# A change to a kernel

A Trainium2 kernel in Tile for eight cores. Each change is traced through the code before it is run; then its result is given, and at the end why.

## The inputs

From the reference program:

~~~python
D_MODEL = 1024
BATCH = 1
SEQ = 256
DEPTH = 2
HEAD_DIM = 64
ROPE_THETA = 10000.0
RMS_EPS = 1e-6
A_HEADS = 8
A_KV = 1
A_WINDOW = 128
A_QBLOCK = 128
B_HEADS = 8
B_KV = 2
CMP_LEN = 32
CMP_STRIDE = 16
CMP_HIDDEN = 256
SLC_LEN = 64
SLC_TOPN = 8
WIN_LEN = 512
B_QBLOCK = 128
FORCE_BONUS = 1e4
C_HEADS = 16
MOBA_BLOCK = 256
MOBA_TOPK = 3
C_QBLOCK = 32
A_QW = A_HEADS * HEAD_DIM
A_KVW = A_KV * HEAD_DIM
B_QW = B_HEADS * HEAD_DIM
B_KVW = B_KV * HEAD_DIM
B_GATEW = 3 * B_HEADS
C_W = C_HEADS * HEAD_DIM
EVEN_SIZES = (A_QW, A_KVW, A_KVW, A_QW, B_QW, B_KVW, B_KVW, B_KVW, B_KVW, B_KVW, B_KVW, B_GATEW, B_QW)
EVEN_WIDTH = A_QW + 2 * A_KVW + A_QW + B_QW + 6 * B_KVW + B_GATEW + B_QW
EVEN_OUT = A_QW + B_QW
ODD_SIZES = (C_W, C_W, C_W, C_W)
ODD_WIDTH = 4 * C_W
N_EVEN = (DEPTH + 1) // 2
N_ODD = DEPTH // 2
kernel_name = "hybrid_swa_nsa_moba_adaln_trunk"
_drawn_inputs = setup_float32
def setup_float32(seed: int = 0) -> dict:
    key = jax.random.key(0)
    ks = jax.random.split(key, 20)
    nrm = lambda k, shape, sc: jax.random.normal(k, shape, jnp.float32) * sc
    d = D_MODEL
    fl = CMP_LEN * HEAD_DIM
    return {
        "x": nrm(ks[0], (BATCH, SEQ, d), 1.0),
        "c": nrm(ks[1], (BATCH, d), 1.0),
        "w_ada": nrm(ks[2], (DEPTH, d, 3 * d), 0.5 * d ** -0.5),
        "b_ada": nrm(ks[3], (DEPTH, 3 * d), 0.01),
        "norm_g": 1.0 + nrm(ks[4], (DEPTH, d), 0.02),
        "w_in_even": nrm(ks[5], (N_EVEN, d, EVEN_WIDTH), d ** -0.5),
        "a_sinks": nrm(ks[6], (N_EVEN, A_HEADS), 0.5),
        "cmp_pe_k": nrm(ks[7], (N_EVEN, CMP_LEN, HEAD_DIM), 0.1),
        "cmp_w1_k": nrm(ks[8], (N_EVEN, fl, CMP_HIDDEN), fl ** -0.5),
        "cmp_w2_k": nrm(ks[9], (N_EVEN, CMP_HIDDEN, HEAD_DIM), CMP_HIDDEN ** -0.5),
        "cmp_pe_v": nrm(ks[10], (N_EVEN, CMP_LEN, HEAD_DIM), 0.1),
        "cmp_w1_v": nrm(ks[11], (N_EVEN, fl, CMP_HIDDEN), fl ** -0.5),
        "cmp_w2_v": nrm(ks[12], (N_EVEN, CMP_HIDDEN, HEAD_DIM), CMP_HIDDEN ** -0.5),
        "w_out_even": nrm(ks[13], (N_EVEN, EVEN_OUT, d), EVEN_OUT ** -0.5),
        "w_in_odd": nrm(ks[14], (N_ODD, d, ODD_WIDTH), d ** -0.5),
        "w_out_odd": nrm(ks[15], (N_ODD, C_W, d), C_W ** -0.5),
        "final_g": 1.0 + nrm(ks[16], (d,), 0.02),
    }
def setup_float32(seed=0):
    import zlib
    import numpy as np
    out = dict(_drawn_inputs(seed))
    spreads = {}
    factors = {'b_ada': 8.0,
     'norm_g': 8.0,
     'a_sinks': 8.0,
     'cmp_pe_k': 8.0,
     'cmp_w1_k': 4.694,
     'cmp_w2_k': 4.795,
     'cmp_pe_v': 8.0,
     'final_g': 2.865}
    for name, (base, spread) in spreads.items():
        noise = np.random.default_rng([zlib.crc32(name.encode()), seed]).standard_normal(out[name].shape)
        drawn = base * np.exp(spread * noise) if base else spread * noise
        out[name] = __import__('jax').numpy.asarray(drawn.astype(out[name].dtype))
    for name, factor in factors.items():
        out[name] = (out[name] * factor).astype(out[name].dtype)
    return out
def setup_inputs():
    return {k: jnp.asarray(v).astype(jnp.bfloat16) for k, v in setup_float32(0).items()}
~~~

## The kernel

This version passes the check below. Parts that the changes do not touch are left out, as marked.

~~~python
import numpy as np
import ml_dtypes
from concourse import mybir
import concourse.bass as bass
DT = mybir.dt
F32, F16, BF = DT.float32, DT.float16, DT.bfloat16
ALU = mybir.AluOpType
ACTF = mybir.ActivationFunctionType
AX = mybir.AxisListType
GROUPS = [list(range(8))]
NEG = -1e30
EPS = 1e-6
def _run(chains):
    heap = [(t, n, g) for n, (t, g) in enumerate(chains)]
    while heap:
        heap.sort(key=lambda e: (e[0], e[1]))
        t, n, g = heap.pop(0)
        try:
            heap.append((t + next(g), n, g))
        except StopIteration:
            pass
def input_shard_spec():
    cores = ("core_a", "core_b", "hbm")
    return {
        "w_ada": (None, None, cores),
        "b_ada": (None, cores),
        "w_out_even": (None, None, cores),
# ... lines 28 to 35 left out
def _tables():
    inv = np.float32(10000.0) ** (-np.arange(0, 64, 2, dtype=np.float32) / np.float32(64))
    ang = np.arange(256, dtype=np.float32)[:, None] * inv[None, :]
    cos, sin = np.cos(ang), np.sin(ang)
    c2 = np.concatenate([cos, cos], 1).reshape(2, 128, 64).transpose(1, 0, 2)
    s2 = np.concatenate([-sin, sin], 1).reshape(2, 128, 64).transpose(1, 0, 2)
    rope = np.ascontiguousarray(np.stack([c2, s2], 1).reshape(128, 256)).astype(np.float32)
    a = np.arange(128)
    diag = np.where(a[None, :] <= a[:, None], 0.0, NEG)
    prev = np.where(a[None, :] > a[:, None], 0.0, NEG)
    t = np.arange(256)
    ok = (t[:, None] >= 16 * np.arange(15)[None, :] + 31).reshape(2, 128, 15).transpose(1, 0, 2)
    m01 = ok.astype(np.float32).reshape(128, 30)
    f = np.concatenate([np.eye(128), m01], 1).astype(np.float32)
    mbf = np.concatenate(
        [prev, diag, diag, np.where(ok, 0.0, NEG).reshape(128, 30)], 1
    ).astype(ml_dtypes.bfloat16)
    return rope, np.ascontiguousarray(f), np.ascontiguousarray(mbf), np.eye(128).astype(ml_dtypes.bfloat16)
def kernel(tc, ins, outs):
    nc = tc.nc
# ... lines 56 to 59 left out
    btab = nc.inline_tensor(bnp, name="btab")
    itab = nc.inline_tensor(inp, name="itab")
    pid = nc.sync.partition_id()
    pidv = nc.vector.partition_id()
    pidt = nc.tensor.partition_id()
    with tc.sbuf_pool(name="sb", bufs=1) as sb, \
# ... lines 66 to 70 left out
        def S(shape, dt, name):
            return sb.tile(shape, dt, name=name)
        def bank(pool, dt, name):
            n = 512 if dt == F32 else 1024
            tag = {id(pp): "pp", id(pt): "pt", id(pq): "pq"}[id(pool)]
            return pool.tile([128, n], dt, name=name, tag=tag)
        V, A, P, T = nc.vector, nc.scalar, nc.gpsimd, nc.tensor
        warm = pw.tile([128, 512], F32, name="warm")
        wsrc = S([128, 512], BF, "wsrc")
        V.memset(wsrc[:], 0.0)
        tanh0 = S([128, 1], F32, "tanh0")
        def heat(n):
            for _ in range(n):
                T.matmul(warm[:], wsrc[:, 0:128], wsrc[:], start=True, stop=True)
        SYNC = mybir.DependencyInfo(mybir.DependencyClass.Sync, mybir.DependencyReason.SCHED_ONLY)
        gate = {}
        def gated(key, eng, fn):
            gate.setdefault(key, []).append((eng, fn))
        def release(key):
            trig = cc.last_trigger
            for eng, fn in gate.pop(key, []):
                o, i_ = fn()
                d = eng.dma_start(out=o, in_=i_)
                tc.add_manual_dep(d.ins, trig.ins.name, SYNC, reason="loads behind the exchange")
        sy = nc.sync
        c_sb = S([128, 8], BF, "c_sb")
        sy.dma_start(out=c_sb[:], in_=ins["c"][0, :].rearrange("(p k) -> p k", k=8))
        x_sb = S([128, 2, 1024], BF, "x_sb")
        for i in range(2):
            nc.scalar.dma_start(out=x_sb[:, i, :], in_=ins["x"][0, 128 * i:128 * i + 128, :])
        A.activation(tanh0[:], wsrc[:, 0:1], ACTF.Tanh)
        wada = [S([128, 8, 384], BF, f"wada{l}") for l in range(2)]
        def adasrc(l, h):
            return (wada[l][:, 4 * h:4 * h + 4, :],
                    ins["w_ada"][l, :, :].rearrange("(p k) c -> p k c", k=8)[:, 4 * h:4 * h + 4, :])
        idb = S([128, 128], BF, "idb")
        P.dma_start(out=idb[:], in_=itab[:, :])
        for h in range(2):
            o, i_ = adasrc(0, h)
            sy.dma_start(out=o, in_=i_)
        rw = S([54, 128], BF, "rw")
        P.dma_start(out=rw[0:16, :], in_=ins["norm_g"].rearrange("l (k p) -> (l k) p", p=128))
        P.dma_start(out=rw[16:22, :], in_=ins["b_ada"].rearrange("l (j p) -> (l j) p", p=128))
        w0 = S([128, 8, 387], BF, "w0")
        we = ins["w_in_even"]
        j4 = pid % 4
# ... lines 117 to 119 left out
        def w0src(pos, n, off):
            return (w0[:, :, pos:pos + n], we[0, :, bass.ds(off, n)].rearrange("(k p) c -> p k c", p=128))
# ... lines 122 to 136 left out
        bt = S([128, bnp.shape[1]], BF, "bt")
# ... lines 138 to 140 left out
        snk = S([128, 1], BF, "snk")
        gated("E0", sy, lambda: (snk[:], ins["a_sinks"][0, :].partition_broadcast(128)))
        ft = S([128, fnp.shape[1]], F32, "ft")
# ... lines 144 to 147 left out
        def w1src(j):
            return (w1[:, :, j, :], ins["w_in_odd"][0, :, bass.ds(pid * 128 + 1024 * j, 128)].rearrange("(k p) c -> p k c", p=128))
        for j in range(4):
            gated("EK" if j < 2 else "EC", sy, lambda j=j: w1src(j))
        gated("EC", sy, lambda: (wo0[0:64, :, :], weo[0, 512:1024, :].rearrange("(r p) c -> p r c", p=64)))
        gated("EC", sy, lambda: (wo0[64:128, :, :], weo[0, 0:512, :].rearrange("(r p) c -> p r c", p=64)))
        wo1 = S([128, 8, 128], BF, "wo1")
        gated("EC", sy, lambda: (wo1[:], ins["w_out_odd"][0, :, :].rearrange("(r p) c -> p r c", p=128)))
        fg = S([128, 128], BF, "fg")
        gated("EC", sy, lambda: (fg[:], ins["final_g"][:].partition_broadcast(128)))
        rope = rp[:].rearrange("p (t r d) -> p t r d", t=2, r=2)
        idf = ft[:, 0:128]
        m01 = ft[:, 128:158]
        mprev, mdiag, mdiag2 = bt[:, 0:128], bt[:, 128:256], bt[:, 128:384]
        mcmp = bt[:, 384:414]
        def rtab(t, i, u, a=0, b=64):
            return rope[:, t, i, a:b].unsqueeze(1).broadcast_to([128, u, b - a])
        idh = S([128, 128], F16, "idh")
        V.tensor_copy(idh[:], idb[:])
        onesb = S([128, 1], BF, "onesb")
        P.memset(onesb[:], 1.0)
        onesf = S([128, 128], F32, "onesf")
        P.memset(onesf[:], 1.0)
        def rsqrt(y, ss, n):
            m = wk.tile([128, 1], F32, name="rq_m" + n)
            h = wk.tile([128, 1], DT.int32, name="rq_h" + n)
            u = wk.tile([128, 1], F32, name="rq_u" + n)
            w = wk.tile([128, 1], F32, name="rq_w" + n)
            V.tensor_scalar(m[:], ss, 0.25, 256.0 * EPS, ALU.mult, ALU.add)
            yield 200
            V.tensor_scalar(h[:], m[:].bitcast(DT.int32), 1, None, ALU.logical_shift_right)
            yield 200
            V.tensor_scalar(u[:].bitcast(DT.int32), h[:], -1, 0x5F3759DF, ALU.mult, ALU.add)
            yield 200
            V.scalar_tensor_tensor(w[:], u[:], m[:], u[:], ALU.mult, ALU.mult)
            yield 200
            V.scalar_tensor_tensor(u[:], w[:], -3.0, u[:], ALU.add, ALU.mult)
            yield 200
            V.scalar_tensor_tensor(w[:], u[:], m[:], u[:], ALU.mult, ALU.mult)
            yield 200
            V.scalar_tensor_tensor(y, w[:], -12.0, u[:], ALU.add, ALU.mult)
            yield 200
        e0s = S([128, 3], F32, "e0s")
        e0 = S([128, 8, 3], F32, "e0")
        f0s = S([128, 3], F32, "f0s")
        f0 = S([128, 8, 3], F32, "f0")
        eks = [S([128, 194], F16, f"eks{i}") for i in range(2)]
        ek = [S([128, 8, 194], F16, f"ek{i}") for i in range(2)]
        ecs = S([64, 79], F32, "ecs")
        ec = S([64, 8, 79], F32, "ec")
        e1s = [S([128, 128], F16, f"e1s{i}") for i in range(2)]
        e1 = [S([128, 8, 128], F16, f"e1{i}") for i in range(2)]
        e2s = [S([128, 128], F16, f"e2s{i}") for i in range(2)]
# ... lines 201 to 205 left out
        e4s = [S([128, 65], F32, f"e4s{i}") for i in range(2)]
        e4 = [S([128, 8, 65], F32, f"e4{i}") for i in range(2)]
        P.memset(ecs[:], 0.0)
        for i in range(2):
            P.memset(eks[i][:, 192:194], 1.0)
        g4 = S([128, 2, 4], F32, "g4")
        P.memset(g4[:], 1.0)
        va1 = S([128, 2, 2, 65], F16, "va1")
        P.memset(va1[:, :, :, 64:65], 1.0)
        qp = S([128, 2, 2, 128], F16, "qp")
        P.memset(qp[:], 0.0)
        vca = S([15, 65], F16, "vca")
        P.memset(vca[:, 64:65], 1.0)
        E = mybir.EngineType
        bufs = [e0, f0, ec] + ek + e1 + e2 + es + e3 + e4
        with tc.collective(replica_groups=GROUPS, sems=len(bufs), shared_outs=[b[:] for b in bufs]) as cc, \
             tc.manual_schedule(engines={E.PE, E.DVE, E.Activation, E.Pool}):
            sems = list(cc.sems)
            def gather(dst, src, pat="R p f -> S p R f"):
                s = sems.pop(0)
                n = cc.remote_dma_broadcast_einops(dst[:], src[:], remote_sem=s, repeat=pat)
                cc.wait_inc(s, n, acquire=[dst[:]])
            ct = S([128, 8], F32, "ct")
            A.activation(ct[:], c_sb[:], ACTF.Tanh, scale=0.5)
            V.tensor_scalar(ct[:], ct[:], 0.5, 0.5, ALU.mult, ALU.add)
            cf = S([128, 8], F32, "cf")
            V.tensor_tensor(cf[:], c_sb[:], ct[:], ALU.mult)
# ... lines 233 to 250 left out
            def ada(l, dst):
                ps = bank(pp if l else pq, F32, f"ada{l}")
                for k in range(8):
                    for j in range(3):
                        T.matmul(ps[:, 2 * j:2 * j + 2], wada[l][:, k, 128 * j:128 * j + 128], ch[:, k, :],
                                 start=k == 0 and j == 0, stop=k == 7, skip_group_check=True)
                pv = ps[:, 0:6].rearrange("p (j t) -> p j t", t=2)
                tm = S([128, 3], F32, f"adat{l}")
                V.tensor_tensor(tm[:], pv[:, :, 0], rc[:, 16 + 3 * l:19 + 3 * l], ALU.add)
                V.tensor_tensor(dst[:], pv[:, :, 1], tm[:], ALU.add)
            ada(0, e0s)
            gather(e0, e0s)
            release("E0")
            heat(4)
            ssx = S([128, 2], F32, "ssx")
            rs0 = S([128, 2], F32, "rs0")
            sq = S([128, 2, 1024], BF, "sq")
            for i in range(2):
                A.activation(sq[:, i, :], x_sb[:, i, :], ACTF.Square, accum_out=ssx[:, i:i + 1])
            _run([(50 * i, rsqrt(rs0[:, i:i + 1], ssx[:, i:i + 1], f"x{i}")) for i in range(2)])
            e0f = e0[:].rearrange("p r j -> p (r j)")
            sh0 = S([128, 8], F16, "sh0")
            G0 = S([128, 3, 8], F32, "G0")
            V.scalar_tensor_tensor(G0[:, 0, :], e0f[:, 8:16], 1.0, rc[:, 0:8], ALU.add, ALU.mult)
            V.tensor_copy(sh0[:], e0f[:, 0:8])
            V.tensor_scalar(G0[:, 1, :].bitcast(DT.int32), G0[:, 0, :].bitcast(DT.int32), -0x200000, None, ALU.bitwise_and)
            V.tensor_tensor(G0[:, 2, :], G0[:, 0, :], G0[:, 1, :], ALU.subtract)
            hh = S([128, 8, 256], F16, "hh")
            hl = S([128, 8, 256], F16, "hl")
            for k in range(8):
                V.tensor_scalar(hh[:, k, :], xt[:, k, :], G0[:, 1, k:k + 1], None, ALU.mult)
                if k in (0, 2, 4, 6):
                    A.activation(hl[:, k, :], xt[:, k, :], ACTF.Copy, scale=G0[:, 2, k:k + 1])
                elif k in (3, 7):
                    P.tensor_scalar(hl[:, k, :], xt[:, k, :], G0[:, 2, k:k + 1], None, ALU.mult)
                else:
                    V.tensor_scalar(hl[:, k, :], xt[:, k, :], G0[:, 2, k:k + 1], None, ALU.mult)
            swb = S([128, 387], F32, "swb")
            swp = bank(pq, F32, "swp")
            for k in range(8):
                T.matmul(swp[:, 0:256], sh0[:, k:k + 1].broadcast_to([128, 128]), w0[:, k, 0:256], start=k == 0, stop=k == 7)
            pk = bank(pp, F32, "pk")
            pqq = bank(pp, F32, "pqq")
            pz = bank(pp, F32, "pz")
            def proj(p, lo, hi):
                n = hi - lo
                first = True
                for k in range(8):
                    for i in range(2):
                        for h in (hh, hl):
                            T.matmul(p[:, n * i:n * i + n], h[:, k, 128 * i:128 * i + 128], w0[:, k, lo:hi],
                                     start=first, stop=k == 7 and h is hl, skip_group_check=True)
                            first = False
            proj(pk, 0, 128)
            A.copy(swb[:, 0:256], swp[:, 0:256])
            proj(pqq, 128, 256)
            prk = S([128, 2, 128], F32, "prk")
            for i in range(2):
                V.scalar_tensor_tensor(prk[:, i, :], pk[:, 128 * i:128 * i + 128], rs0[:, i:i + 1], swb[:, 0:128], ALU.mult, ALU.add)
            t1 = S([128, 2, 64], F32, "k1")
            t2 = S([128, 2, 64], F32, "k2")
            rr = S([128, 2, 64], F32, "kr")
            skk = S([128, 2, 128], F16, "skk")
            V.tensor_tensor(t2[:, :, 0:32], prk[:, :, 32:64], rope[:, 1, :, 0:32], ALU.mult)
            P.tensor_tensor(t1[:], prk[:, :, 0:64], rope[:, 0], ALU.mult)
            V.tensor_tensor(t2[:, :, 32:64], prk[:, :, 0:32], rope[:, 1, :, 32:64], ALU.mult)
            V.tensor_tensor(rr[:], t1[:], t2[:], ALU.add)
            for i in range(2):
                A.copy(eks[i][:, 128:192], prk[:, i, 64:128])
            V.tensor_copy(skk[:, :, 0:64], rr[:])
            V.tensor_tensor(skk[:, :, 64:128], rr[:], skk[:, :, 0:64], ALU.subtract)
            tk = bank(pt, F16, "tk")
            for i in range(2):
                T.transpose(tk[:, 128 * i:128 * i + 128], skk[:, i, :], idh[:])
            V.tensor_copy(eks[0][:, 0:128], tk[:, 0:128])
            A.copy(eks[1][:, 0:128], tk[:, 128:256])
            for i in range(2):
                gather(ek[i], eks[i])
            release("EK")
            st = S([128, 2, 2, 192], F16, "st")
            TQ = S([128, 2, 4, 128], F16, "TQ")
# ... lines 332 to 335 left out
            for i in range(2):
                q1 = wk.tile([128, 2, 64], F32, name="q1")
                q2 = wk.tile([128, 2, 64], F32, name="q2")
                qr = wk.tile([128, 2, 64], F32, name="qr")
# ... lines 340 to 347 left out
                for n, (u, o) in enumerate([(0, 0), (0, 64), (1, 0), (1, 64)]):
                    T.transpose(ps[:, 128 * n:128 * n + 128], st[:, i, u, o:o + 128], idh[:])
                A.activation(TQ[:, i].rearrange("p u d -> p (u d)"), ps[:, 0:512], ACTF.Copy, scale=0.125)
            rps2 = bank(pt, BF, "rps2")
            T.transpose(rps2[:, 0:54], rw[:], idb[0:54, 0:54])
            peT = S([128, 32], BF, "peT")
            V.tensor_copy(peT[:], rps2[:, 22:54])
            hp = bank(pq, F32, "hp")
            for n in range(2):
                for m in range(16):
                    T.matmul(hp[64 * n:64 * n + 64, 0:15], w1c[:, n, m, :],
                             peT[:, 16 * n + m:16 * n + m + 1].broadcast_to([128, 15]),
                             start=m == 0, stop=False, skip_group_check=True)
            proj(pz, 256, 387)
            swz = bank(pp, F32, "swz")
            for k in range(8):
                T.matmul(swz[:, 0:131], sh0[:, k:k + 1].broadcast_to([128, 128]), w0[:, k, 256:387], start=k == 0, stop=k == 7)
            A.copy(swb[:, 256:387], swz[:, 0:131])
            sz = S([128, 2, 2, 64], F32, "sz")
            prz = S([128, 2, 131], F32, "prz")
            ez = S([128, 2, 131], F32, "ez")
            snkf = S([128, 2], F32, "snkf")
            F = {}
            def zchain():
                V.tensor_copy(snkf[:, 0:1], snk[:])
                V.tensor_scalar(snkf[:, 1:2], snk[:], -1.0, None, ALU.mult)
                for i in range(2):
                    V.scalar_tensor_tensor(prz[:, i, :], pz[:, 131 * i:131 * i + 131], rs0[:, i:i + 1], swb[:, 256:387], ALU.mult, ALU.add)
                    yield 300
                A.activation(ez[:], prz[:], ACTF.Tanh, scale=0.5)
                yield 500
                V.tensor_scalar(ez[:], ez[:], 0.5, 0.5, ALU.mult, ALU.add)
                yield 400
                P.tensor_copy(g4[:, :, 0:3], ez[:, :, 128:131])
                P.tensor_tensor(sz[:].rearrange("p i b d -> p i (b d)"), prz[:, :, 0:128], ez[:, :, 0:128], ALU.mult)
                F["z"] = 1
                yield 1
            own = S([128, 5], F32, "own")
            gate0, gate1, G1 = own[:, 0:1], own[:, 1:2], own[:, 4:5]
            xot = S([128, 256], F32, "xot")
            shb = S([128, 512], F32, "shb")
            wog = S([128, 8, 128], F16, "wog")
            cT = S([128, 2, 128], F16, "cT")
            sv = pidv // 4 * 4
            sq4 = pidt // 4 * 4
            hu = S([128, 15], F32, "hu")
            hx = S([128, 15], F32, "hx")
            hg = S([128, 2, 15], F16, "hg")
            kcs = S([64, 79], F32, "kcs")
            kst = S([128, 15], F16, "kst")
            nmc = S([128, 2], F32, "nmc")
            pc = S([128, 30], F16, "pc")
            pcT = S([15, 256], F16, "pcT")
            dc = S([128, 2], F32, "dc")
            def cmp():
                vps = bank(pt, F16, "vps")
                for i in range(2):
                    T.transpose(vps[0:64, 128 * i:128 * i + 128],
                                ek[i][:, bass.ds(sq4 + 1, 1), 128:192].rearrange("p o f -> p (o f)"), idh[:])
                for i in range(2):
                    for e in range(2):
                        src = ek[i][0:64, bass.ds(sv + 1, 1), 0:128].rearrange("p o (s e) -> p (o s) e", e=2)[:, :, e]
                        V.tensor_copy(cT[64 * e:64 * e + 64, 0, 64 * i:64 * i + 64], src)
                for e in range(2):
# ... lines 412 to 422 left out
                yield 250
                V.scalar_tensor_tensor(hx[:], hu[:], 1.0, hp[:, 0:15], ALU.add, ALU.mult)
                yield 200
                V.tensor_scalar(hg[:, 0, :], hx[:], 0.5, None, ALU.mult)
                yield 200
                V.scalar_tensor_tensor(hg[:, 1, :], hx[:], 0.5, hg[:, 0, :], ALU.mult, ALU.subtract)
                yield 200
                kp = bank(pq, F32, "kp")
                T.matmul(kp[0:15, 64:128], hg[64:128, 0, :], w2c[64:128, :], start=True, stop=True, skip_group_check=True)
                for t in range(2):
                    T.matmul(kp[0:64, 0:15], w2c[0:64, :], hg[0:64, t, :], start=t == 0, stop=t == 1, skip_group_check=True)
                yield 300
                A.copy(ecs[0:15, 15:79], kp[0:15, 64:128])
                V.tensor_copy(ecs[:, 0:15], kp[0:64, 0:15])
                yield 200
                gather(ec, ecs)
                release("EC")
                yield 1700
                V.tensor_reduce(kcs[:], ec[:, bass.ds(sv, 4), :].rearrange("p t f -> p f t"), AX.X, ALU.add)
                yield 400
                V.tensor_copy(kst[0:64, :], kcs[:, 0:15])
                A.copy(vca[:, 0:64], kcs[0:15, 15:79])
                yield 200
                V.tensor_tensor(kst[64:128, :], kcs[:, 0:15], kst[0:64, :], ALU.subtract)
                yield 200
                sC = bank(pq, F32, "sC")
                T.matmul(sC[:, 0:30], idb[:], mcmp, start=True, stop=False, skip_group_check=True)
                for i in range(2):
                    for t in range(2):
                        T.matmul(sC[:, 15 * i:15 * i + 15], TQ[:, i, 2 + t, :], kst[:], start=False, stop=t == 1, skip_group_check=True)
                yield 400
                V.tensor_reduce(nmc[:], sC[:, 0:30].rearrange("p (i c) -> p i c", i=2), AX.X, ALU.max, negate=True)
                yield 200
                for i in range(2):
                    A.activation(pc[:, 15 * i:15 * i + 15], sC[:, 15 * i:15 * i + 15], ACTF.Exp, bias=nmc[:, i:i + 1])
                yield 350
                V.tensor_tensor(pc[:], pc[:], m01, ALU.mult)
                yield 200
                tpc = bank(pt, F16, "tpc")
                for i in range(2):
                    T.transpose(tpc[0:15, 128 * i:128 * i + 128], pc[:, 15 * i:15 * i + 15], idh[:])
                yield 250
                V.tensor_copy(pcT[:], tpc[0:15, 0:256])
                yield 300
                pvc = bank(pq, F32, "pvc")
                for i in range(2):
                    T.matmul(pvc[:, 65 * i:65 * i + 65], pcT[:, 128 * i:128 * i + 128], vca[:], start=True, stop=True, skip_group_check=True)
                yield 250
                F["pcv"] = pcv = pvc[:, 0:130].rearrange("p (i d) -> p i d", i=2)
                V.tensor_scalar(dc[:], pcv[:, :, 64], 1e-30, None, ALU.max)
                yield 200
                V.reciprocal(dc[:], dc[:])
                yield 200
                V.tensor_tensor(dc[:], dc[:], g4[:, :, 0], ALU.mult)
                F["c"] = 1
                yield 1
            def side():
                ada(1, f0s)
                yield 1500
                gather(f0, f0s)
                yield 2000
                f0f = f0[:].rearrange("p r j -> p (r j)")
                sh1 = S([128, 8], F16, "sh1")
                V.tensor_copy(sh1[:], f0f[:, 0:8])
                V.tensor_copy(own[:, 1:2], f0f[:, bass.ds(pidv + 16, 1)])
                V.tensor_copy(own[:, 2:3], f0f[:, bass.ds(pidv + 8, 1)])
                V.tensor_copy(own[:, 0:1], e0f[:, bass.ds(pidv + 16, 1)])
                V.tensor_copy(own[:, 3:4], rc[:, bass.ds(pidv + 8, 1)])
                yield 500
                V.scalar_tensor_tensor(G1, own[:, 2:3], 1.0, own[:, 3:4], ALU.add, ALU.mult)
                P.tensor_copy(xot[:], xt[:, bass.ds(nc.gpsimd.partition_id(), 1), :].rearrange("p o f -> p (o f)"))
                dg = S([128, 128], F32, "dg")
                V.tensor_scalar(dg[:], idf, gate1, None, ALU.mult)
                F["f"] = 1
                yield 1
                while "c" not in F:
                    yield 100
                yield 800
                gps = bank(pq, F32, "gps")
                T.matmul(gps[:, 0:128], onesf[:], dg[:], start=True, stop=True)
                yield 700
                gr = S([128, 128], F32, "gr")
                A.copy(gr[:], gps[:, 0:128])
                for r in range(8):
                    P.tensor_tensor(wog[:, r, :], wo1[:, r, :], gr[:], ALU.mult)
                yield 1500
                shp = bank(pq, F32, "shp")
                for k in range(8):
                    T.matmul(shp[:], sh1[:, k:k + 1].broadcast_to([128, 128]), w1[:, k].rearrange("p j c -> p (j c)"),
                             start=k == 0, stop=k == 7)
                yield 2000
                A.copy(shb[:], shp[:])
                F["shb"] = 1
            def attn0(i):
                nk = 128 * (i + 1)
                sS = bank(pp, F32, f"sS{i}")
                sv3 = sS[:, 0:2 * nk].rearrange("p (b k) -> p b k", b=2)
                first = True
                for kb in (range(i, -1, -1)):
                    o = sv3[:, :, 128 * kb:128 * kb + 128]
                    if kb == i:
                        T.matmul(o, idb[:], mdiag2, start=True, stop=False, skip_group_check=True)
                    for t in range(2):
                        T.matmul(o, TQ[:, i, 2 + t, :], ek[kb][:, bass.ds(sq4 + 2, 2), 0:128],
# ... lines 527 to 536 left out
                nm = wk.tile([128, 3], F32, name="nm")
# ... lines 538 to 540 left out
                pr = wk.tile([128, 3, 256], F16, name="pr")
                esk = wk.tile([128, 1], F32, name="esk")
# ... lines 543 to 549 left out
                pT = wk.tile([128, 6, 128], F16, name="pT")
# ... lines 551 to 571 left out
                den = wk.tile([128, 3], F32, name="den")
# ... lines 573 to 581 left out
                o3 = wk.tile([128, 3, 64], F32, name="o3")
# ... lines 583 to 589 left out
                V.scalar_tensor_tensor(o3[:, 1, :], F["pcv"][:, i, 0:64], dc[:, i:i + 1], o3[:, 1, :], ALU.mult, ALU.add)
                yield 200
                ob = wk.tile([128, 128], F16, name="ob")
# ... lines 593 to 610 left out
                sqb = wk.tile([128, 128], BF, name="sqb")
# ... lines 612 to 627 left out
            def layer1(i):
# ... lines 629 to 632 left out
                ssr = wk.tile([128, 1], F32, name="ssr")
# ... lines 634 to 640 left out
                p1 = wk.tile([128, 512], F32, name="p1")
# ... lines 642 to 644 left out
                t1 = wk.tile([128, 4, 64], F32, name="u1")
                t2 = wk.tile([128, 4, 64], F32, name="u2")
# ... lines 647 to 650 left out
                qk = wk.tile([128, 256], F16, name="qk")
# ... lines 652 to 674 left out
                nm = wk.tile([128, 2], F32, name="nm1")
                V.tensor_reduce(nm[:], s3, AX.X, ALU.max, negate=True)
                yield 400 + 250 * i
                pr = wk.tile([128, 2, 256], F16, name="pr1")
                tp = bank(pt, F16, f"tq{i}")
                pT = wk.tile([128, 4, 128], F16, name="pT1")
# ... lines 681 to 687 left out
                ez = wk.tile([128, 128], F32, name="ez1")
# ... lines 689 to 698 left out
                sz1 = wk.tile([128, 128], F32, name="sz1")
# ... lines 700 to 704 left out
                den = wk.tile([128, 2], F32, name="den1")
                V.reciprocal(den[:], pvv[:, :, 64])
                yield 200
                o1 = wk.tile([128, 2, 64], F32, name="o1")
                V.tensor_tensor(o1[:], pvv[:, :, 0:64], den[:].unsqueeze(2).broadcast_to([128, 2, 64]), ALU.mult)
                yield 300
                o2 = wk.tile([128, 128], F16, name="o2")
# ... lines 712 to 730 left out
                s2 = wk.tile([128, 128], F32, name="s2")
# ... lines 732 to 736 left out
                ssr = wk.tile([128, 1], F32, name="ssf")
                V.tensor_reduce(ssr[:], e4[i][:, :, 64], AX.X, ALU.add)
                yield 200
                rf = wk.tile([128, 1], F32, name="rf")
                yield from rsqrt(rf[:], ssr[:], "z")
                fo = S([128, 8, 128], BF, f"fo{i}")
                V.tensor_scalar(fo[:], e4[i][:, :, 0:64].bitcast(F16), rf[:], None, ALU.mult)
                sy.dma_start(out=out[0, 128 * i:128 * i + 128, :], in_=fo[:].rearrange("p r c -> p (r c)"))
            _run([(0, zchain()), (0, side()), (2500, cmp()), (2600, attn0(0)), (3500, attn0(1))])
~~~

## The check

Each version is built for the chip and then run in the instruction-level simulator with its race detector on. The run must end, and the outputs must be finite and agree with the reference within bounds. A version can fail by a data race, a semaphore race, a deadlock, NaN or inf, wrong values, a read of memory that it has not written, or a refusal by the build. The simulator fills memory that was never written with NaN and refuses most reads of bytes that still belong to an earlier tile. Tile gives a tile its slot at its first write; tiles of one tag take their slots in the order in which the code first writes them, while other ready work may be reordered; a deadlock over slots is found when the kernel is built.

## Change 1, to the kernel above

~~~diff
--- before.py
+++ after.py
@@ -10,6 +10,7 @@
 GROUPS = [list(range(8))]
 NEG = -1e30
 EPS = 1e-6
+NULL = -1e20
 def _run(chains):
     heap = [(t, n, g) for n, (t, g) in enumerate(chains)]
     while heap:
@@ -45,10 +46,10 @@
     prev = np.where(a[None, :] > a[:, None], 0.0, NEG)
     t = np.arange(256)
     ok = (t[:, None] >= 16 * np.arange(15)[None, :] + 31).reshape(2, 128, 15).transpose(1, 0, 2)
-    m01 = ok.astype(np.float32).reshape(128, 30)
-    f = np.concatenate([np.eye(128), m01], 1).astype(np.float32)
+    mc = np.concatenate([np.where(ok, 0.0, NEG), np.full((128, 2, 1), NULL)], 2).reshape(128, 32)
+    f = np.eye(128).astype(np.float32)
     mbf = np.concatenate(
-        [prev, diag, diag, np.where(ok, 0.0, NEG).reshape(128, 30)], 1
+        [prev, diag, diag, mc], 1
     ).astype(ml_dtypes.bfloat16)
     return rope, np.ascontiguousarray(f), np.ascontiguousarray(mbf), np.eye(128).astype(ml_dtypes.bfloat16)
 def kernel(tc, ins, outs):
@@ -93,6 +94,8 @@
                 d = eng.dma_start(out=o, in_=i_)
                 tc.add_manual_dep(d.ins, trig.ins.name, SYNC, reason="loads behind the exchange")
         sy = nc.sync
+        idb = S([128, 128], BF, "idb")
+        sy.dma_start(out=idb[:], in_=itab[:, :])
         c_sb = S([128, 8], BF, "c_sb")
         sy.dma_start(out=c_sb[:], in_=ins["c"][0, :].rearrange("(p k) -> p k", k=8))
         x_sb = S([128, 2, 1024], BF, "x_sb")
@@ -103,8 +106,6 @@
         def adasrc(l, h):
             return (wada[l][:, 4 * h:4 * h + 4, :],
                     ins["w_ada"][l, :, :].rearrange("(p k) c -> p k c", k=8)[:, 4 * h:4 * h + 4, :])
-        idb = S([128, 128], BF, "idb")
-        P.dma_start(out=idb[:], in_=itab[:, :])
         for h in range(2):
             o, i_ = adasrc(0, h)
             sy.dma_start(out=o, in_=i_)
@@ -157,13 +158,12 @@
         gated("EC", sy, lambda: (fg[:], ins["final_g"][:].partition_broadcast(128)))
         rope = rp[:].rearrange("p (t r d) -> p t r d", t=2, r=2)
         idf = ft[:, 0:128]
-        m01 = ft[:, 128:158]
         mprev, mdiag, mdiag2 = bt[:, 0:128], bt[:, 128:256], bt[:, 128:384]
-        mcmp = bt[:, 384:414]
+        mcmp = bt[:, 384:416]
         def rtab(t, i, u, a=0, b=64):
             return rope[:, t, i, a:b].unsqueeze(1).broadcast_to([128, u, b - a])
         idh = S([128, 128], F16, "idh")
-        V.tensor_copy(idh[:], idb[:])
+        P.tensor_copy(idh[:], idb[:])
         onesb = S([128, 1], BF, "onesb")
         P.memset(onesb[:], 1.0)
         onesf = S([128, 128], F32, "onesf")
@@ -193,8 +193,8 @@
         f0 = S([128, 8, 3], F32, "f0")
         eks = [S([128, 194], F16, f"eks{i}") for i in range(2)]
         ek = [S([128, 8, 194], F16, f"ek{i}") for i in range(2)]
-        ecs = S([64, 79], F32, "ecs")
-        ec = S([64, 8, 79], F32, "ec")
+        ecs = S([128, 82], F16, "ecs")
+        ec = S([128, 8, 82], F16, "ec")
         e1s = [S([128, 128], F16, f"e1s{i}") for i in range(2)]
         e1 = [S([128, 8, 128], F16, f"e1{i}") for i in range(2)]
         e2s = [S([128, 128], F16, f"e2s{i}") for i in range(2)]
@@ -206,6 +206,7 @@
         e4s = [S([128, 65], F32, f"e4s{i}") for i in range(2)]
         e4 = [S([128, 8, 65], F32, f"e4{i}") for i in range(2)]
         P.memset(ecs[:], 0.0)
+        P.memset(ecs[0:16, 80:82], 0.25)
         for i in range(2):
             P.memset(eks[i][:, 192:194], 1.0)
         g4 = S([128, 2, 4], F32, "g4")
@@ -214,8 +215,6 @@
         P.memset(va1[:, :, :, 64:65], 1.0)
         qp = S([128, 2, 2, 128], F16, "qp")
         P.memset(qp[:], 0.0)
-        vca = S([15, 65], F16, "vca")
-        P.memset(vca[:, 64:65], 1.0)
         E = mybir.EngineType
         bufs = [e0, f0, ec] + ek + e1 + e2 + es + e3 + e4
         with tc.collective(replica_groups=GROUPS, sems=len(bufs), shared_outs=[b[:] for b in bufs]) as cc, \
@@ -258,16 +257,16 @@
                 tm = S([128, 3], F32, f"adat{l}")
                 V.tensor_tensor(tm[:], pv[:, :, 0], rc[:, 16 + 3 * l:19 + 3 * l], ALU.add)
                 V.tensor_tensor(dst[:], pv[:, :, 1], tm[:], ALU.add)
+            heat(6)
             ada(0, e0s)
             gather(e0, e0s)
             release("E0")
-            heat(4)
+            heat(9)
             ssx = S([128, 2], F32, "ssx")
             rs0 = S([128, 2], F32, "rs0")
             sq = S([128, 2, 1024], BF, "sq")
             for i in range(2):
                 A.activation(sq[:, i, :], x_sb[:, i, :], ACTF.Square, accum_out=ssx[:, i:i + 1])
-            _run([(50 * i, rsqrt(rs0[:, i:i + 1], ssx[:, i:i + 1], f"x{i}")) for i in range(2)])
             e0f = e0[:].rearrange("p r j -> p (r j)")
             sh0 = S([128, 8], F16, "sh0")
             G0 = S([128, 3, 8], F32, "G0")
@@ -281,10 +280,11 @@
                 V.tensor_scalar(hh[:, k, :], xt[:, k, :], G0[:, 1, k:k + 1], None, ALU.mult)
                 if k in (0, 2, 4, 6):
                     A.activation(hl[:, k, :], xt[:, k, :], ACTF.Copy, scale=G0[:, 2, k:k + 1])
-                elif k in (3, 7):
+                elif k == 5:
                     P.tensor_scalar(hl[:, k, :], xt[:, k, :], G0[:, 2, k:k + 1], None, ALU.mult)
                 else:
                     V.tensor_scalar(hl[:, k, :], xt[:, k, :], G0[:, 2, k:k + 1], None, ALU.mult)
+            _run([(50 * i, rsqrt(rs0[:, i:i + 1], ssx[:, i:i + 1], f"x{i}")) for i in range(2)])
             swb = S([128, 387], F32, "swb")
             swp = bank(pq, F32, "swp")
             for k in range(8):
@@ -306,19 +306,19 @@
             proj(pqq, 128, 256)
             prk = S([128, 2, 128], F32, "prk")
             for i in range(2):
-                V.scalar_tensor_tensor(prk[:, i, :], pk[:, 128 * i:128 * i + 128], rs0[:, i:i + 1], swb[:, 0:128], ALU.mult, ALU.add)
+                V.scalar_tensor_tensor(prk[:, i, 0:64], pk[:, 128 * i:128 * i + 64], rs0[:, i:i + 1], swb[:, 0:64], ALU.mult, ALU.add)
             t1 = S([128, 2, 64], F32, "k1")
             t2 = S([128, 2, 64], F32, "k2")
             rr = S([128, 2, 64], F32, "kr")
             skk = S([128, 2, 128], F16, "skk")
             V.tensor_tensor(t2[:, :, 0:32], prk[:, :, 32:64], rope[:, 1, :, 0:32], ALU.mult)
-            P.tensor_tensor(t1[:], prk[:, :, 0:64], rope[:, 0], ALU.mult)
+            V.tensor_tensor(t1[:], prk[:, :, 0:64], rope[:, 0], ALU.mult)
             V.tensor_tensor(t2[:, :, 32:64], prk[:, :, 0:32], rope[:, 1, :, 32:64], ALU.mult)
             V.tensor_tensor(rr[:], t1[:], t2[:], ALU.add)
-            for i in range(2):
-                A.copy(eks[i][:, 128:192], prk[:, i, 64:128])
             V.tensor_copy(skk[:, :, 0:64], rr[:])
             V.tensor_tensor(skk[:, :, 64:128], rr[:], skk[:, :, 0:64], ALU.subtract)
+            for i in range(2):
+                V.scalar_tensor_tensor(eks[i][:, 128:192], pk[:, 128 * i + 64:128 * i + 128], rs0[:, i:i + 1], swb[:, 64:128], ALU.mult, ALU.add)
             tk = bank(pt, F16, "tk")
             for i in range(2):
                 T.transpose(tk[:, 128 * i:128 * i + 128], skk[:, i, :], idh[:])
@@ -358,19 +358,29 @@
                     T.matmul(hp[64 * n:64 * n + 64, 0:15], w1c[:, n, m, :],
                              peT[:, 16 * n + m:16 * n + m + 1].broadcast_to([128, 15]),
                              start=m == 0, stop=False, skip_group_check=True)
-            proj(pz, 256, 387)
             swz = bank(pp, F32, "swz")
-            for k in range(8):
-                T.matmul(swz[:, 0:131], sh0[:, k:k + 1].broadcast_to([128, 128]), w0[:, k, 256:387], start=k == 0, stop=k == 7)
-            A.copy(swb[:, 256:387], swz[:, 0:131])
             sz = S([128, 2, 2, 64], F32, "sz")
             prz = S([128, 2, 131], F32, "prz")
             ez = S([128, 2, 131], F32, "ez")
             snkf = S([128, 2], F32, "snkf")
             F = {}
+            V.tensor_copy(snkf[:, 0:1], snk[:])
+            V.tensor_scalar(snkf[:, 1:2], snk[:], -1.0, None, ALU.mult)
             def zchain():
-                V.tensor_copy(snkf[:, 0:1], snk[:])
-                V.tensor_scalar(snkf[:, 1:2], snk[:], -1.0, None, ALU.mult)
+                first = True
+                for k in range(8):
+                    for i in range(2):
+                        for h in (hh, hl):
+                            T.matmul(pz[:, 131 * i:131 * i + 131], h[:, k, 128 * i:128 * i + 128], w0[:, k, 256:387],
+                                     start=first, stop=k == 7 and h is hl, skip_group_check=True)
+                            first = False
+                    if k % 2:
+                        yield 600
+                for k in range(8):
+                    T.matmul(swz[:, 0:131], sh0[:, k:k + 1].broadcast_to([128, 128]), w0[:, k, 256:387], start=k == 0, stop=k == 7)
+                yield 700
+                A.copy(swb[:, 256:387], swz[:, 0:131])
+                yield 200
                 for i in range(2):
                     V.scalar_tensor_tensor(prz[:, i, :], pz[:, 131 * i:131 * i + 131], rs0[:, i:i + 1], swb[:, 256:387], ALU.mult, ALU.add)
                     yield 300
@@ -378,8 +388,8 @@
                 yield 500
                 V.tensor_scalar(ez[:], ez[:], 0.5, 0.5, ALU.mult, ALU.add)
                 yield 400
-                P.tensor_copy(g4[:, :, 0:3], ez[:, :, 128:131])
-                P.tensor_tensor(sz[:].rearrange("p i b d -> p i (b d)"), prz[:, :, 0:128], ez[:, :, 0:128], ALU.mult)
+                V.tensor_copy(g4[:, :, 0:3], ez[:, :, 128:131])
+                V.tensor_tensor(sz[:].rearrange("p i b d -> p i (b d)"), prz[:, :, 0:128], ez[:, :, 0:128], ALU.mult)
                 F["z"] = 1
                 yield 1
             own = S([128, 5], F32, "own")
@@ -393,11 +403,9 @@
             hu = S([128, 15], F32, "hu")
             hx = S([128, 15], F32, "hx")
             hg = S([128, 2, 15], F16, "hg")
-            kcs = S([64, 79], F32, "kcs")
-            kst = S([128, 15], F16, "kst")
             nmc = S([128, 2], F32, "nmc")
-            pc = S([128, 30], F16, "pc")
-            pcT = S([15, 256], F16, "pcT")
+            pc = S([128, 32], F16, "pc")
+            pcT = S([16, 256], F16, "pcT")
             dc = S([128, 2], F32, "dc")
             def cmp():
                 vps = bank(pt, F16, "vps")
@@ -432,47 +440,46 @@
                 for t in range(2):
                     T.matmul(kp[0:64, 0:15], w2c[0:64, :], hg[0:64, t, :], start=t == 0, stop=t == 1, skip_group_check=True)
                 yield 300
-                A.copy(ecs[0:15, 15:79], kp[0:15, 64:128])
-                V.tensor_copy(ecs[:, 0:15], kp[0:64, 0:15])
+                A.copy(ecs[0:15, 16:80], kp[0:15, 64:128])
+                V.tensor_copy(ecs[0:64, 0:15], kp[0:64, 0:15])
+                yield 200
+                V.tensor_tensor(ecs[64:128, 0:15], kp[0:64, 0:15], ecs[0:64, 0:15], ALU.subtract)
                 yield 200
                 gather(ec, ecs)
                 release("EC")
-                yield 1700
-                V.tensor_reduce(kcs[:], ec[:, bass.ds(sv, 4), :].rearrange("p t f -> p f t"), AX.X, ALU.add)
-                yield 400
-                V.tensor_copy(kst[0:64, :], kcs[:, 0:15])
-                A.copy(vca[:, 0:64], kcs[0:15, 15:79])
-                yield 200
-                V.tensor_tensor(kst[64:128, :], kcs[:, 0:15], kst[0:64, :], ALU.subtract)
-                yield 200
+                yield 1300
                 sC = bank(pq, F32, "sC")
-                T.matmul(sC[:, 0:30], idb[:], mcmp, start=True, stop=False, skip_group_check=True)
+                T.matmul(sC[:, 0:32], idb[:], mcmp, start=True, stop=False, skip_group_check=True)
                 for i in range(2):
                     for t in range(2):
-                        T.matmul(sC[:, 15 * i:15 * i + 15], TQ[:, i, 2 + t, :], kst[:], start=False, stop=t == 1, skip_group_check=True)
-                yield 400
-                V.tensor_reduce(nmc[:], sC[:, 0:30].rearrange("p (i c) -> p i c", i=2), AX.X, ALU.max, negate=True)
+                        for r in range(4):
+                            T.matmul(sC[:, 16 * i:16 * i + 16], TQ[:, i, 2 + t, :],
+                                     ec[:, bass.ds(sq4 + r, 1), 0:16].rearrange("p o f -> p (o f)"),
+                                     start=False, stop=t == 1 and r == 3, skip_group_check=True)
+                yield 700
+                V.tensor_reduce(nmc[:], sC[:, 0:32].rearrange("p (i c) -> p i c", i=2), AX.X, ALU.max, negate=True)
                 yield 200
                 for i in range(2):
-                    A.activation(pc[:, 15 * i:15 * i + 15], sC[:, 15 * i:15 * i + 15], ACTF.Exp, bias=nmc[:, i:i + 1])
+                    A.activation(pc[:, 16 * i:16 * i + 16], sC[:, 16 * i:16 * i + 16], ACTF.Exp, bias=nmc[:, i:i + 1])
                 yield 350
-                V.tensor_tensor(pc[:], pc[:], m01, ALU.mult)
-                yield 200
                 tpc = bank(pt, F16, "tpc")
                 for i in range(2):
-                    T.transpose(tpc[0:15, 128 * i:128 * i + 128], pc[:, 15 * i:15 * i + 15], idh[:])
-                yield 250
-                V.tensor_copy(pcT[:], tpc[0:15, 0:256])
+                    T.transpose(tpc[0:16, 128 * i:128 * i + 128], pc[:, 16 * i:16 * i + 16], idh[:])
+                yield 250
+                V.tensor_copy(pcT[:], tpc[0:16, 0:256])
                 yield 300
                 pvc = bank(pq, F32, "pvc")
                 for i in range(2):
-                    T.matmul(pvc[:, 65 * i:65 * i + 65], pcT[:, 128 * i:128 * i + 128], vca[:], start=True, stop=True, skip_group_check=True)
-                yield 250
+                    for r in range(4):
+                        T.matmul(pvc[:, 65 * i:65 * i + 65], pcT[:, 128 * i:128 * i + 128],
+                                 ec[0:16, bass.ds(sq4 + r, 1), 16:81].rearrange("p o f -> p (o f)"),
+                                 start=i == 0 and r == 0, stop=r == 3, skip_group_check=True)
+                yield 350
                 F["pcv"] = pcv = pvc[:, 0:130].rearrange("p (i d) -> p i d", i=2)
-                V.tensor_scalar(dc[:], pcv[:, :, 64], 1e-30, None, ALU.max)
-                yield 200
-                V.reciprocal(dc[:], dc[:])
-                yield 200
+                V.reciprocal(dc[:], pcv[:, :, 64])
+                yield 200
+                while "z" not in F:
+                    yield 100
                 V.tensor_tensor(dc[:], dc[:], g4[:, :, 0], ALU.mult)
                 F["c"] = 1
                 yield 1
@@ -490,27 +497,26 @@
                 V.tensor_copy(own[:, 3:4], rc[:, bass.ds(pidv + 8, 1)])
                 yield 500
                 V.scalar_tensor_tensor(G1, own[:, 2:3], 1.0, own[:, 3:4], ALU.add, ALU.mult)
-                P.tensor_copy(xot[:], xt[:, bass.ds(nc.gpsimd.partition_id(), 1), :].rearrange("p o f -> p (o f)"))
+                A.copy(xot[:], xt[:, bass.ds(nc.scalar.partition_id(), 1), :].rearrange("p o f -> p (o f)"))
                 dg = S([128, 128], F32, "dg")
                 V.tensor_scalar(dg[:], idf, gate1, None, ALU.mult)
                 F["f"] = 1
                 yield 1
-                while "c" not in F:
-                    yield 100
-                yield 800
-                gps = bank(pq, F32, "gps")
+                gps = bank(pp, F32, "gps")
                 T.matmul(gps[:, 0:128], onesf[:], dg[:], start=True, stop=True)
                 yield 700
                 gr = S([128, 128], F32, "gr")
                 A.copy(gr[:], gps[:, 0:128])
+                yield 1000
                 for r in range(8):
                     P.tensor_tensor(wog[:, r, :], wo1[:, r, :], gr[:], ALU.mult)
-                yield 1500
-                shp = bank(pq, F32, "shp")
+                shp = bank(pp, F32, "shp")
                 for k in range(8):
                     T.matmul(shp[:], sh1[:, k:k + 1].broadcast_to([128, 128]), w1[:, k].rearrange("p j c -> p (j c)"),
                              start=k == 0, stop=k == 7)
-                yield 2000
+                    if k % 2:
+                        yield 600
+                yield 500
                 A.copy(shb[:], shp[:])
                 F["shb"] = 1
             def attn0(i):
@@ -742,4 +748,4 @@
                 fo = S([128, 8, 128], BF, f"fo{i}")
                 V.tensor_scalar(fo[:], e4[i][:, :, 0:64].bitcast(F16), rf[:], None, ALU.mult)
                 sy.dma_start(out=out[0, 128 * i:128 * i + 128, :], in_=fo[:].rearrange("p r c -> p (r c)"))
-            _run([(0, zchain()), (0, side()), (2500, cmp()), (2600, attn0(0)), (3500, attn0(1))])
+            _run([(2500, cmp()), (4500, attn0(0)), (5000, zchain()), (5200, attn0(1)), (8000, side())])
~~~

### Trace

1. The hunks in order.
- NULL is -1e20. `mc` is (128,2,16) reshaped to 32 columns. `f` loses m01, so `fnp` has 128 columns and `bnp` 416.
- The `idb` load moves to sync. `idh` is copied on Pool. `mcmp` is `bt[:, 384:416]`.
- `ecs`/`ec` become F16, [128,82] and [128,8,82]; a 0.25 memset is added; `vca` goes.
- heat is 6 before and 9 after ada(0). rsqrt moves behind the hh/hl loop. Pool does only k=5 of hl.
- `prk` keeps 64 of its columns from pk; V writes `eks` 128:192 from pk; t1 moves to V.
- The pz and swz matmuls (tag pp) move into zchain. The snkf writes move ahead of the chains. The g4 and sz writes move to V.
- cmp: kst, kcs and the masking multiply go. PE sums four ranks straight from `ec`. cmp waits for "z".
- side: xot is copied on ACT, gps and shp take tag pp, and the wait for "c" goes.
- New start times: cmp 2500, attn0(0) 4500, zchain 5000, attn0(1) 5200, side 8000.

2. Tables. `np.where(ok, 0, NEG)` is (128,2,15), and concatenation with (128,2,1) on axis 2 gives (128,2,16), which reshapes to 32. Then 128*3+32 = 416, and `mcmp` reads 384:416. `bt` and `ft` take their widths from the arrays. `idf` reads 0:128 of a 128-wide `ft`. Every m01 use in the printed lines is removed. The shapes agree.

3. idb and idh. The DMA writes all of `idb` before the copy; Pool reads and writes SBUF only, which is legal. The first printed PE read of `idh` follows in code order, and Tile supplies the cross-engine semaphore.

4. Who writes each byte of `ecs`? The first memset zeroes all 128x82. The second sets rows 0..15, columns 80:82, to 0.25. Both are Pool instructions and touch the same partitions on the same Q7 core (core 0 owns 0-15), so the cores cannot cross here. ACT writes rows 0..14, columns 16:80; V writes rows 0..63, columns 0:15; then V writes rows 64..127, columns 0:15. Column 15 stays zero on all rows, and row 15 of 16:80 stays zero. Nothing is unwritten.

5. The new low-half instruction is `V.tensor_tensor(ecs[64:128, 0:15], kp[0:64, 0:15], ecs[0:64, 0:15], ALU.subtract)`. Does it break an operand rule? One input is PSUM and one SBUF, so the Trainium skill page on PSUM, which allows one PSUM tensor input on VectorE, is satisfied. There are not two SBUF inputs, so the quadrant hang does not apply. The F16 hi half is written by the preceding V copy; that same-engine read-after-write needs a semaphore, and Tile tracks it from the tile access. The output goes to SBUF, so the PSUM narrow-write rule is not involved.

6. Is the score sum the same? Old: kst was hi/lo of the four-rank sum. New: for i=0, t=0, r=0..3, `sC[:, 0:16]` adds TQ times the rank's hi/lo stack, then t=1 again; i=1 fills 16:32. `sq4 + r` is 0..3 or 4..7, inside 8. The mask matmul has start=True over 0:32; all 16 others accumulate onto set bits. Hi plus lo per rank keeps close to 22 bits. V partials round to F16, about 5e-4 relative, which is small beside bf16 inputs.

7. Null column by numbers. Row t=0: scores -1e30 in 0..14 and bf16(-1e20) in column 15, where K is zero, so the value is unchanged. nmc is its negative; exp(0)=1 in column 15, and exp(-1e30+1e20)=0 elsewhere. The numerator is 1 times row 15 = 0, and the denominator 4*0.25 = 1. Row t=31: column 0 is visible, the null gives exp(-1e20)=0, and the denominator is the ordinary sum, at least about 1. Row t=255: all 15 visible. `reciprocal` never sees zero, and no infinity arises; the old floor of 1e-30 is not needed.

8. pvc. `ec[0:16, ds, 16:81]` has 65 columns, the last being column 80 with 0.25; pcT is [16,256], all written from `tpc[0:16, 0:256]`. Only i=0, r=0 has start=True. That clears the bank's bits; for i=1 the first matmul at columns 65:130 finds clear bits and overwrites, then r=1..3 add. The PSUM page states this for disjoint columns in one bank. For i=0 no later start clears its partial sum. Correct.

9. pz across yields. `first` is true once, the other i region overwrites on clear bits, and matmuls from other chains use other banks. On k=1,3,5,7 it yields; swz follows, then ACT copies it to swb 256:387 before the V reads. The writes and reads remain in order.

10. g4 and sz now come later. g4 was memset to 1.0, so a read traced before zchain's copy would silently give a wrong gate. cmp now has `while "z" not in F: yield 100` before its read. attn0's reads are partly left out; snkf, its likely early need, moved ahead of all chains. zchain waits on no flag, so no flag cycle forms with cmp.

11. Do gated loads precede their readers? release("EC") follows gather(ec), traced well before side's wo1 reads: side starts at 8000 and adds 1500+2000+500+1+700+1000, about 13700, before wog. cmp's printed yields to the release are 1550 plus a few left-out ones, so about 4100 plus. w1 is read later still. The lost wait on "c" does no harm here. G1 and own are used after F["f"], whose readers are left out.

12. Semaphores. sems pops now give ec an earlier one than f0. All cores run the same code, each gather has its own semaphore, and the count is unchanged at len(bufs). last_trigger at "EC" is still the ec exchange, since release follows gather with no yield.

13. Slot cycle in pp? First writes go sS0 (4500), pz (5000), sS1 (5200), swz (about 7400), ada1 (8000). Pool depths are in left-out lines. swz could need sS0's slot; sS0's readers are the early max and exp, by time estimate traced before 7400. ada1, gps and shp each have a short reader behind them. pq is relieved of two tiles while pvc waits for attn0. A cycle is not shown, but the left-out attn0 lines prevent closing this fully.

14. Remaining changes. rs0 is computed before its first reader (prk). `eks` V writes read pk, swb and rs0, and each gather follows. prk 64:128 has no printed reader. `A.copy(xot...)` reads SBUF with a register offset from the scalar engine's own partition_id; ds+1 stays within 8. hl covers k=0,2,4,6 on ACT, 5 on Pool, and 1,3,7 on V: all eight.

15. Weighing. No certain fault appears. The riskiest new accesses are the PE reads of `ec` as a four-rank sum with a null column, closed by the two memsets and `start=i == 0 and r == 0`. The residual risk is pp slots and hidden reads of g4. The forecast is a pass.

Verdict before the run: it passes the check (chance of passing: 82 in 100).

### Result

The version passed the check.

## Why change 1 passed

A near version read memory that it had not written, or went out of bounds:

~~~text
concourse.bass_interp.WorkerFailure: Worker process crashed during simulation: 1 (exit code 1), 2 (exit code 1), 3 (exit code 1), 4 (exit code 1), 5 (exit code 1), 6 (exit code 1), 7 (exit code 1), 8 (exit code 1)
Worker 1 raised RuntimeError: Attempt to read data for sbuf tensor snkf_539 (id: 101) accessed memory that's uninitialized
(The other workers' errors are in this exception's `raised`, and on stderr.)
~~~

From that version to this one:

~~~diff
--- before.py
+++ after.py
@@ -365,4 +365,6 @@
             snkf = S([128, 2], F32, "snkf")
             F = {}
+            V.tensor_copy(snkf[:, 0:1], snk[:])
+            V.tensor_scalar(snkf[:, 1:2], snk[:], -1.0, None, ALU.mult)
             def zchain():
                 first = True
@@ -380,6 +382,4 @@
                 A.copy(swb[:, 256:387], swz[:, 0:131])
                 yield 200
-                V.tensor_copy(snkf[:, 0:1], snk[:])
-                V.tensor_scalar(snkf[:, 1:2], snk[:], -1.0, None, ALU.mult)
                 for i in range(2):
                     V.scalar_tensor_tensor(prz[:, i, :], pz[:, 131 * i:131 * i + 131], rs0[:, i:i + 1], swb[:, 256:387], ALU.mult, ALU.add)
~~~

The deciding rule comes from the code and the message. Tile orders a read only behind writes traced before it, and `_run` traces the chains in time order.

`snkf` is a single-slot tile that is easily read too early. In the near version its two copies stood in `zchain`, after the matmul yields. `zchain` starts at 5000, so they were traced at 5000 + 4·600 + 700 + 200 = 8300. `attn0(0)` starts at 4500 and `attn0(1)` at 5200. The message names a read of `snkf` bytes that were uninitialized. The readers are likely in the left-out lines of `attn0`, traced before 8300 and so with no writer to wait for.

The passing version places `V.tensor_copy(snkf[:, 0:1], snk[:])` and `V.tensor_scalar(snkf[:, 1:2], ...)` ahead of `zchain` and `_run`. Every chain's read then follows them and gets its dependency. In the kernel before the change, these lines opened `zchain` at time 0, before `attn0(0)` at 2600; that start time protected them.

For `g4`, `while "z" not in F` does the same job in `cmp`. A read traced before `zchain`'s copy could return the memset 1.0 and raise no message (not run).

On a chip. No chip run of this version is shown, and a pass in the simulator leaves that open.

The trace in hindsight. The forecast was right. Step 10 decided it: it saw that `snkf`, "its likely early need", had moved ahead of all chains, but it did not compute 8300 against 4500. That need rested on left-out `attn0` lines; the near run now confirms an early reader. Step 13 left the `pp` slots open, and its account of when slots come free was an estimate. The build and run settle that there is no slot cycle. Step 11's release timing rested partly on left-out yields, and step 10's hidden reads of `g4` were unseen; the passing values show no harm from either in the simulator.

To carry over. When a generator chain is started later or given yields before its writes, list every tile it writes that another chain reads, and compare the trace time of the write with each reader's start. Move the write ahead of the chains or add a flag wait.
